# A change to a kernel

A Trainium2 kernel in raw Bass. Each change is traced through the code before it is run; then its result is given, and at the end why.

## The inputs

From the reference program:

~~~python
D_MODEL = 1024
BATCH = 1
SEQ = 2048
DEPTH = 1
HEAD_DIM = 64
RET_WIDTH = D_MODEL // 4
RET_HEADS = RET_WIDTH // HEAD_DIM
RET_CHUNK = 128
CONV_WIDTH = D_MODEL // 4
CONV_K = 3
NSA_WIDTH = D_MODEL // 2
NSA_HEADS = NSA_WIDTH // HEAD_DIM
NSA_KV_GROUPS = 2
NSA_HPG = NSA_HEADS // NSA_KV_GROUPS
NSA_KV_WIDTH = NSA_KV_GROUPS * HEAD_DIM
CMP_LEN = 32
CMP_STRIDE = 16
SLC_LEN = 64
SLC_TOPK = 8
SLC_QBLOCK = 32
WIN_LEN = 256
WIN_QBLOCK = 128
MIX_WIDTH = RET_WIDTH + CONV_WIDTH + NSA_WIDTH
D_FF = 4 * D_MODEL
XPOS_BASE = 10000.0
EPS = 1e-6
NEG_INF = -1e30
FORCE_BONUS = 1e4
IN_WIDTHS = (RET_WIDTH,) * 4 + (CONV_WIDTH,) * 3 + (NSA_WIDTH,) + (NSA_KV_WIDTH,) * 6 + (3 * NSA_HEADS,)
IN_WIDTH = sum(IN_WIDTHS)
kernel_name = 'hybrid_retnet_shortconv_nsa_block'
_drawn_inputs = setup_inputs
def setup_inputs(seed: int = 0) -> dict:
    key = jax.random.key(seed)
    ks = jax.random.split(key, 18)
    f32 = jnp.float32
    def nrm(k, shape, scale):
        return jax.random.normal(k, shape, f32) * scale
    return {
        'x': nrm(ks[0], (BATCH, SEQ, D_MODEL), 1.0),
        'norm_mix': 1.0 + nrm(ks[1], (DEPTH, D_MODEL), 0.05),
        'w_in': nrm(ks[2], (DEPTH, D_MODEL, IN_WIDTH), D_MODEL ** -0.5),
        'conv_w': nrm(ks[3], (DEPTH, CONV_K, CONV_WIDTH), CONV_K ** -0.5),
        'nsa_q_norm': 1.0 + nrm(ks[4], (DEPTH, HEAD_DIM), 0.05),
        'nsa_k_norm': 1.0 + nrm(ks[5], (DEPTH, HEAD_DIM), 0.05),
        'cmp_pe_k': nrm(ks[6], (DEPTH, CMP_LEN, HEAD_DIM), 0.1),
        'cmp_w1_k': nrm(ks[7], (DEPTH, CMP_LEN * HEAD_DIM, HEAD_DIM), (CMP_LEN * HEAD_DIM) ** -0.5),
        'cmp_w2_k': nrm(ks[8], (DEPTH, HEAD_DIM, HEAD_DIM), HEAD_DIM ** -0.5),
        'cmp_pe_v': nrm(ks[9], (DEPTH, CMP_LEN, HEAD_DIM), 0.1),
        'cmp_w1_v': nrm(ks[10], (DEPTH, CMP_LEN * HEAD_DIM, HEAD_DIM), (CMP_LEN * HEAD_DIM) ** -0.5),
        'cmp_w2_v': nrm(ks[11], (DEPTH, HEAD_DIM, HEAD_DIM), HEAD_DIM ** -0.5),
        'w_out': nrm(ks[12], (DEPTH, MIX_WIDTH, D_MODEL), MIX_WIDTH ** -0.5),
        'norm_mlp': 1.0 + nrm(ks[13], (DEPTH, D_MODEL), 0.05),
        'w_up': nrm(ks[14], (DEPTH, D_MODEL, D_FF), D_MODEL ** -0.5),
        'w_down': nrm(ks[15], (DEPTH, D_FF, D_MODEL), D_FF ** -0.5),
    }
def setup_inputs(seed=0):
    import zlib
    import numpy as np
    out = dict(_drawn_inputs(seed))
    spreads = {}
    factors = {'nsa_q_norm': 8.0, 'nsa_k_norm': 8.0, 'cmp_pe_k': 8.0, 'cmp_pe_v': 3.375}
    for name, (base, spread) in spreads.items():
        noise = np.random.default_rng([zlib.crc32(name.encode()), seed]).standard_normal(out[name].shape)
        drawn = base * np.exp(spread * noise) if base else spread * noise
        out[name] = jnp.asarray(drawn.astype(out[name].dtype))
    for name, factor in factors.items():
        out[name] = (out[name] * factor).astype(out[name].dtype)
    return out
~~~

## The kernel

This version passes the check below. Parts that the changes do not touch are left out, as marked.

~~~python
from contextlib import ExitStack
import numpy as np
import concourse.bass as bass
from concourse import mybir
ALU = mybir.AluOpType
ACT = mybir.ActivationFunctionType
F32 = mybir.dt.float32
F32R = mybir.dt.float32r
BF16 = mybir.dt.bfloat16
AX_X = mybir.AxisListType.X
P = 128
BANK = 512
EPS = 1e-6
class Space:
    def __init__(self, nc, stack, phase):
        self.nc, self.stack, self.phase = nc, stack, phase
    def sb(self, name, shape, dt=F32):
        return self.stack.enter_context(self.nc.sbuf_tensor(f"{self.phase}_{name}", shape, dt))
    def ps(self, name, shape, dt=F32):
        return self.stack.enter_context(self.nc.psum_tensor(f"{self.phase}_{name}", shape, dt))
    def sem(self, name):
        return self.stack.enter_context(self.nc.semaphore(f"{self.phase}_{name}"))
    def sems(self, name, n):
        return [self.sem(f"{name}{i}") for i in range(n)]
def projection_phase(nc, x, norm_mix, w_in, identity, z):
    S, D = x.shape
    N = w_in.shape[1]
    KT = D // P
    HALVES = 2
    TT = S // P // HALVES
    NB = 9
    BW = N // NB
    RING = 3
    GB = D // BANK
    ZR = 4
    XR = 4
# ... lines 37 to 40 left out
        ident = m.sb("ident", [P, P])
        gain = m.sb("gain", [P, D])
        neg_half = m.sb("neg_half", [P, 1])
        xt = m.sb("x_tile", [P, XR, D])
        xn = m.sb("x_normed", [P, 2, D])
        squares = m.sb("squares", [P, 2, D], BF16)
        sum_sq = m.sb("sum_sq", [P, 2])
        mean_sq = m.sb("mean_sq", [P, 2])
        rstd = m.sb("rstd", [P, 2])
        h_hi = m.sb("hT_hi", [P, KT, TT * P], F32R)
        h_lo = m.sb("hT_lo", [P, KT, TT * P], F32R)
        w_raw = m.sb("w_raw", [P, RING, KT, BW])
        w_hi = m.sb("w_hi", [P, RING, KT, BW], F32R)
        w_lo = m.sb("w_lo", [P, RING, KT, BW], F32R)
        z_out = m.sb("z_out", [P, ZR, BW])
        tp = [m.ps(f"transposed{i}", [P, BANK]) for i in range(2 * GB)]
        acc = [m.ps(f"acc{i}", [P, BANK]) for i in range(ZR)]
        const_in = m.sem("const_in")
        const_set = m.sem("const_set")
        x_in = m.sems("x_in", XR)
        squared = m.sem("squared")
        mean_done = m.sem("mean_done")
        rstd_done = m.sem("rstd_done")
        normed = m.sem("normed")
        transposed = m.sem("transposed")
        hi_done = m.sem("hi_done")
        lo_done = m.sem("lo_done")
        w_loaded = m.sems("w_loaded", RING)
        w_hi_done = m.sem("w_hi_done")
        w_lo_done = m.sem("w_lo_done")
        product = m.sem("product")
# ... lines 72 to 74 left out
        block = stack.enter_context(nc.Block())
# ... lines 76 to 80 left out
            def load_w(n, u, col):
                if not isinstance(n, int) or n >= RING:
                    sp.wait_ge(w_lo_done, n - RING + 1)
                sp.dma_start(w_raw[:, u, :, :], w_view[:, :, bass.ds(col, BW)]).then_inc(w_loaded[u], 16)
# ... lines 85 to 114 left out
            def load_x(n):
                if n < HALVES * TT:
                    if n >= XR:
                        act.wait_ge(normed, n - XR + 1)
                    act.dma_start(xt[:, n % XR, :], x[n * P:(n + 1) * P, :]).then_inc(x_in[n % XR], 16)
            def square(n):
                act.wait_ge(x_in[n % XR], 16 * (n // XR + 1))
                if n >= 2:
                    act.wait_ge(mean_done, n - 1)
                nc.scalar.activation(squares[:, n % 2, :], xt[:, n % XR, :], ACT.Square,
                                     accum_out=sum_sq[:, n % 2:n % 2 + 1]).then_inc(squared, 1)
            def high(n):
                act.wait_ge(transposed, n + 1)
                c = n % TT * P
                for g in range(GB):
                    copy = nc.scalar.copy(h_hi[:, 4 * g:4 * g + 4, c:c + P],
                                          tp[n % 2 * GB + g][:, :].rearrange("p (k c) -> p k c", c=P))
                copy.then_inc(hi_done, 1)
# ... lines 133 to 194 left out
            def norm(n):
                b = n % 2
                dve.wait_ge(rstd_done, n + 1)
                if n >= 2:
                    dve.wait_ge(transposed, n - 1)
                nc.vector.scalar_tensor_tensor(
                    out=xn[:, b, :], in0=xt[:, n % XR, :], scalar=rstd[:, b:b + 1], in1=gain[:, :],
                    op0=ALU.mult, op1=ALU.mult).then_inc(normed, 1)
            def low(n):
                dve.wait_ge(hi_done, n + 1)
                c = n % TT * P
                for g in range(GB):
                    sub = nc.vector.tensor_tensor(
                        h_lo[:, 4 * g:4 * g + 4, c:c + P],
                        tp[n % 2 * GB + g][:, :].rearrange("p (k c) -> p k c", c=P),
                        h_hi[:, 4 * g:4 * g + 4, c:c + P].bitcast(F32), ALU.subtract)
                sub.then_inc(lo_done, 1)
# ... lines 212 to 241 left out
            def multiply(n, u, t):
                if t == 0:
                    pe.wait_ge(w_lo_done, n + 1)
                s = t % ZR
                pe.wait_ge(copied, n * TT + (t + 1))
                rows = slice(t * P, (t + 1) * P)
                for k in range(KT):
                    for a, w in ((h_hi, w_hi), (h_lo, w_hi), (h_hi, w_lo)):
                        mm = nc.tensor.matmul(acc[s][:, 0:BW], a[:, k, rows], w[:, u, k, :],
                                              start=k == 0 and a is h_hi and w is w_hi,
                                              stop=k == KT - 1 and w is w_lo)
                mm.then_inc(product, 1)
            def transpose(n):
                pe.wait_ge(normed, n + 1)
                if n >= 2:
                    pe.wait_ge(lo_done, n - 1)
                for k in range(KT):
                    mm = nc.tensor.transpose(tp[n % 2 * GB + k // 4][:, k % 4 * P:k % 4 * P + P],
                                             xn[:, n % 2, k * P:(k + 1) * P], ident[:, :])
                mm.then_inc(transposed, 1)
# ... lines 262 to 293 left out
GROUPS = 2
HPG = 4
NSA_HEADS = GROUPS * HPG
STRIDE, CMP_LEN, SLC_LEN, TOPK = 16, 32, 64, 8
# ... lines 298 to 303 left out
WR = WIN_TILES + 1
QR = 3
# ... lines 306 to 310 left out
        self.ident = m.sb("ident", [P, P])
# ... lines 312 to 330 left out
    S = z.shape[0]
    NT = S // P
# ... lines 333 to 337 left out
        ident = consts.ident
# ... lines 339 to 346 left out
        gain = consts.k_gains
# ... lines 348 to 354 left out
        rstd = m.sb("rstd", [P, GROUPS])
# ... lines 356 to 359 left out
        ident_in = m.sem("ident_in")
# ... lines 361 to 372 left out
        first = m.sem("first_product")
# ... lines 374 to 377 left out
        squares = m.sem("squares")
# ... lines 379 to 384 left out
        block = stack.enter_context(nc.Block())
# ... lines 386 to 555 left out
class Plan:
    def __init__(self, tiles):
        units = tiles * GROUPS
        first = self.front(0) + self.select(0) + self.front(1) + self.selected_maxima(0)
        self.steps = self.prep(0) + merge(first, self.prep(1))
        for u in range(units):
# ... lines 562 to 566 left out
            if u + 2 < units:
                pieces = self.prep(i + 2) if i + 2 < tiles else []
                half = len(pieces) // GROUPS
# ... lines 570 to 622 left out
def mixers_phase(nc, z, tables, consts, cmp_k, cmp_v, mixed_out):
    S = z.shape[0]
    NT = S // P
# ... lines 626 to 628 left out
    RW = RET_HEADS * HEAD
    CW = CC - CB_
    PR = 5
    SR = 4
    LOADS = 5
    with ExitStack() as stack:
        m = Space(nc, stack, "mix")
        ident, ident_bf, ones = consts.ident, consts.ident_bf, consts.ones
# ... lines 637 to 646 left out
        mixed = m.sb("mixed", [P, QR, 2 * RW + NSA_HEADS * HEAD])
# ... lines 648 to 665 left out
        rstd = m.sb("rstd", [P, NSA_HEADS + 2 * GROUPS])
# ... lines 667 to 699 left out
        squared = m.sem("squared")
# ... lines 701 to 704 left out
        normed = m.sem("normed")
# ... lines 706 to 733 left out
        block = stack.enter_context(nc.Block())
# ... lines 735 to 745 left out
        def _(sp):
# ... lines 747 to 776 left out
        def _(pool):
# ... lines 778 to 838 left out
        def _(act):
            for step in plan.steps:
                kind, u = step[0], step[1]
# ... lines 842 to 918 left out
                elif kind == "scores":
# ... lines 920 to 923 left out
                    if step[2] == CMP:
                        ins = nc.scalar.copy(probs[:, p % PR, :], score_ps[n % 2][:, :])
                    else:
                        ins = nc.scalar.activation(probs[:, p % PR, :], score_ps[n % 2][:, :], ACT.Exp)
                    ins.then_inc(score_read, 1)
        @block.vector
        def _(dve):
# ... lines 931 to 941 left out
            for step in plan.steps:
                kind, u = step[0], step[1]
                if kind == "prep":
# ... lines 945 to 977 left out
                    elif piece == "low":
# ... lines 979 to 982 left out
                        nc.vector.tensor_tensor(q_pack[:, :, HEAD:].bitcast(F32R), qn[:, :, :], q_pack[:, :, 0:HEAD],
                                                ALU.subtract).then_inc(packs_ready, 1)
                    elif piece == "read scores":
                        dve.wait_ge(prep_sum, fill_n(i, "scores") + 1)
                        nc.vector.tensor_tensor(ret_scores[:, :, :].rearrange("p h c -> p (h c)"),
                                                prep_ps[:, :], decay[:, :, :].rearrange("p h c -> p (h c)"),
                                                ALU.mult).then_inc(prep_read_dve, 1)
                    elif piece == "read output":
# ... lines 991 to 998 left out
                        nc.vector.tensor_tensor(state[:, :, :], state[:, :, :], bank[:, 1, :, :],
                                                ALU.add).then_inc(prep_read_dve, 1)
                    elif piece == "output sums":
                        dve.wait_ge(o_squared, i + 1)
                        nc.vector.tensor_reduce(o_ssq[:, :], o_sq[:, :, :], AX_X, ALU.add).then_inc(o_ssq_ready, 1)
                elif kind == "compressed":
# ... lines 1005 to 1009 left out
                    nc.vector.tensor_scalar(neg_max[:, CMP, :], top[:, CMP, :], MASKED / 10, -1.0,
                                            ALU.max, ALU.mult).then_inc(cmp_max_ready, 1)
# ... lines 1012 to 1031 left out
                elif kind == "post":
# ... lines 1033 to 1044 left out
                    if branch == CMP:
# ... lines 1046 to 1066 left out
                        nc.vector.tensor_scalar(selection[:, 64:64 + NBLK], chosen[:, :], -1e38, MASKED,
                                                ALU.is_gt, ALU.mult).then_inc(sel_ready, 1)
                        dve.wait_ge(sel_ready, u + 1)
                    else:
# ... lines 1071 to 1074 left out
                        nc.vector.tensor_tensor(weighted[:, :, :], out[:, :, 0:HEAD], bc(weight[:, :], HEAD),
                                                ALU.mult).then_inc(read, 1)
                        dve.wait_ge(read, count)
                        add = nc.vector.tensor_tensor(dst, dst, weighted[:, :, :], ALU.add)
                        if branch == SLC:
                            add.then_inc(nsa_mixed, 1)
# ... lines 1081 to 1084 left out
        def _(pe):
            pe.wait_ge(cleared, 1)
            for step in plan.steps:
                kind, u = step[0], step[1]
# ... lines 1089 to 1164 left out
                elif kind == "select":
                    pe.wait_ge(sel_ready, u + 1)
                    pe.wait_ge(front_read, 2 * u + 2)
                    nc.tensor.transpose(front_ps[:, BANK - P:], selection[:, :], ident[:, :]).then_inc(select_sum, 1)
# ... lines 1169 to 1176 left out
                elif kind == "scores":
# ... lines 1178 to 1182 left out
                    if branch == CMP:
# ... lines 1184 to 1187 left out
                        continue
                    pe.wait_ge(score_read, plan.scores_n[u, branch, "row"] + 1)
                    heads = slice(g * HPG, (g + 1) * HPG)
                    if branch == WIN:
                        ka, kb, cols, qa = ka_w, kb_w, slice(j % WR * P, (j % WR + 1) * P), qa_w
                        mask = {i: causal[:, :], i - 2: beyond[:, :]}.get(j)
                    else:
                        ka, kb, cols, qa = ka_s, kb_s, slice(j * P, (j + 1) * P), qa_s
                        mask = causal[:, :] if j == i else None
                    nc.tensor.matmul(bank[:, :], ka[0:MAX_ROW + 1, g, cols], qa[0:MAX_ROW + 1, qr, heads, :],
                                     start=True, stop=False)
                    mm = nc.tensor.matmul(bank[:, :], kb[:, g, cols], qb[:, qr, heads, :], start=False,
                                          stop=mask is None)
                    if mask is not None:
# ... lines 1202 to 1204 left out
                elif kind == "values":
# ... lines 1206 to 1229 left out
                elif kind == "turn":
                    branch = step[2]
                    pe.wait_ge(lift_done[branch], u + 1)
                    bank = selected_ps[u % 2] if branch == SLC else front_ps
                    for h in range(HPG):
                        mm = nc.tensor.transpose(bank[:, h * VROWS:(h + 1) * VROWS],
# ... lines 1236 to 1408 stand in the diff
    TT = T // P
    GROUPS = S // T
    FB = 2 * P
    FT = FB // P
    NB = FF // FB
    CB = D // BANK
# ... lines 1415 to 1422 stand in the diff
        y = m.sb("y", [P, 2, TT, D])
        xn = m.sb("x_normed", [P, TT, D])
        squares = m.sb("squares", [P, TT, D], BF16)
        sum_sq = m.sb("sum_sq", [P, TT])
        mean_sq = m.sb("mean_sq", [P, TT])
        rstd = m.sb("rstd", [P, TT])
        h_hi = m.sb("hT_hi", [P, KT, T], F32R)
        h_lo = m.sb("hT_lo", [P, KT, T], F32R)
        up_raw = m.sb("up_raw", [P, KT, FB])
        up_hi = m.sb("up_hi", [P, 2, KT, FB], F32R)
        up_lo = m.sb("up_lo", [P, 2, KT, FB], F32R)
        dn_raw = m.sb("down_raw", [P, FT, D])
        dn_hi = m.sb("down_hi", [P, 2, FT, D], F32R)
        dn_lo = m.sb("down_lo", [P, 2, FT, D], F32R)
        relu = m.sb("relu", [P, 2, T])
        f = m.sb("f", [P, 2, T])
        f_hi = m.sb("f_hi", [P, 2, FT, T], F32R)
        f_lo = m.sb("f_lo", [P, 2, FT, T], F32R)
        tp = [m.ps(f"transposed{i}", [P, BANK]) for i in range(GB)]
        up_ps = [m.ps(f"up{i}", [P, BANK]) for i in range(2)]
        acc = [m.ps(f"acc{i}", [P, BANK]) for i in range(AR)]
# ... lines 1444 to 1449 stand in the diff
        rstd_done = m.sem("rstd_done")
        normed = m.sem("normed")
        transposed = m.sem("transposed")
        hi_done = m.sem("hi_done")
        lo_done = m.sem("lo_done")
        up_loaded = m.sem("up_loaded")
        dn_loaded = m.sem("down_loaded")
        up_hi_done = m.sem("up_hi_done")
        dn_hi_done = m.sem("down_hi_done")
        up_lo_done = m.sem("up_lo_done")
        dn_lo_done = m.sem("down_lo_done")
        up_sum = m.sem("up_sum")
        relu_done = m.sem("relu_done")
        f_done = m.sem("f_done")
        f_hi_done = m.sem("f_hi_done")
        f_lo_done = m.sem("f_lo_done")
        dn_sum = m.sem("down_sum")
# ... lines 1467 to 1504 stand in the diff
        @block.gpsimd
        def _(pool):
            pool.sem_inc(up_lo_done, 1)
            pool.sem_inc(dn_lo_done, 1)
            nc.gpsimd.memset(neg_half[:, :], -0.5).then_inc(const_set, 1)
            pool.wait_ge(const_set, 1)
            def split_up(n, b):
                pool.wait_ge(up_hi_done, n + 1)
                nc.gpsimd.tensor_tensor(up_lo[:, b, :, :], up_raw[:, :, :], up_hi[:, b, :, :].bitcast(F32),
                                        ALU.subtract).then_inc(up_lo_done, 1)
            def split_down(n, b):
                pool.wait_ge(dn_hi_done, n + 1)
                nc.gpsimd.tensor_tensor(dn_lo[:, b, :, :], dn_raw[:, :, :], dn_hi[:, b, :, :].bitcast(F32),
                                        ALU.subtract).then_inc(dn_lo_done, 1)
            def root(g):
                if g >= 1:
                    pool.wait_ge(normed, g * TT)
                for t in range(TT):
                    pool.wait_ge(squared, g * TT + t + 1)
                    nc.gpsimd.tensor_scalar(mean_sq[:, t:t + 1], sum_sq[:, t:t + 1], 1.0 / D, EPS,
                                            ALU.mult, ALU.add).then_inc(mean_done, 1)
# ... lines 1526 to 1544 stand in the diff
                act.wait_ge(up_loaded, n * 16 + 16)
                act.wait_ge(up_sum, (n + 1) * FT)
                nc.scalar.copy(up_hi[:, b, :, :], up_raw[:, :, :]).then_inc(up_hi_done, 1)
            def split_down(n, b):
# ... lines 1549 to 1555 stand in the diff
                    act.wait_ge(f_done, k + 1)
                    nc.scalar.activation(relu[:, t % 2, :], up_ps[t % 2][:, :], ACT.Relu).then_inc(relu_done, 1)
                for t in range(FT):
# ... lines 1559 to 1607 stand in the diff
                for t in range(FT):
                    k = n * FT + t
                    dve.wait_ge(relu_done, k + 3)
                    dve.wait_ge(f_lo_done, k + 1)
                    nc.vector.tensor_tensor(f[:, t % 2, :], relu[:, t % 2, :], relu[:, t % 2, :],
                                            ALU.mult).then_inc(f_done, 1)
                for t in range(FT):
                    dve.wait_ge(f_hi_done, n * FT + (t + 1))
                    nc.vector.tensor_tensor(f_lo[:, b, t, :], f[:, t % 2, :], f_hi[:, b, t, :].bitcast(F32),
                                            ALU.subtract).then_inc(f_lo_done, 1)
            def add(n, yb, sums=range(SUMS)):
                for i in sums:
                    tt, c = divmod(i, CB)
                    cols = slice(c * BANK, (c + 1) * BANK)
                    dve.wait_ge(dn_sum, n * SUMS + (2 * SUMS + i + 1))
# ... lines 1623 to 1668 stand in the diff
                pe.wait_ge(up_lo_done, n + 2)
                for t in range(FT):
                    pe.wait_ge(relu_done, n * FT + (t + 1))
                    cols = slice(t * P, (t + 1) * P)
                    for k in range(KT):
                        for w, h in ((up_hi, h_hi), (up_lo, h_hi), (up_hi, h_lo)):
                            mm = nc.tensor.matmul(up_ps[t % 2][:, :], w[:, b, k, cols], h[:, k, :],
# ... lines 1676 to 1720 stand in the diff
    angle = (np.arange(S, dtype=f)[:, None] * inv_freq[None, :]).astype(f)
    cos, sin = np.cos(angle), np.sin(angle)
    rotation = np.stack([np.repeat(cos, 2, axis=1), np.stack([-sin, sin], axis=-1).reshape(S, HEAD)], axis=1)
    log_gamma = np.log(f(1) - f(2) ** (f(-5) - np.arange(RET_HEADS, dtype=f))).astype(f)
    idx = np.arange(P, dtype=f)
    rel = idx[None, :] - idx[:, None]
    scale = f(HEAD ** -0.5)
    decay = np.where(rel[:, None, :] >= 0, np.exp(log_gamma[None, :, None] * np.maximum(rel, 0)[:, None, :]), 0) * scale
    row_decay = np.stack([np.exp(log_gamma[None, :] * (idx[:, None] + 1)),
                          np.exp(log_gamma[None, :] * (P - 1 - idx[:, None])) * scale,
                          np.broadcast_to(np.exp(log_gamma * P)[None, :], (P, RET_HEADS))], axis=1)
    windows = (S - CMP_LEN) // STRIDE + 1
    blocks = S // SLC_LEN
# ... lines 1734 to 1737 left out
    t_blk = (np.arange(S) // SLC_LEN)[:, None]
# ... lines 1739 to 1741 left out
    selection = np.stack([1e4 * forced, eligible, eligible - 1], axis=1)
    block_rows = (np.arange(S)[None, :] // SLC_LEN == np.arange(blocks)[:, None])
    tables = {"identity": np.eye(P), "rotation": rotation, "decay": decay, "row_decay": row_decay,
              "overlap": overlap, "selection": selection, "block_rows": block_rows}
    return {name: np.ascontiguousarray(t, dtype=f) for name, t in tables.items()}
def build_layer(nc, a, out):
    _, S, D = a["x"].shape
    N = a["w_in"].shape[2]
# ... lines 1750 to 1756 stand in the diff
        m = Space(nc, stack, "keys")
        cmp_k = m.sb("cmp_k", [P, GROUPS, P])
        cmp_v = m.sb("cmp_v", [P, GROUPS, HEAD + S // SLC_LEN])
        consts = Constants(m, S, CC - CB_)
        compress_phase(nc, z, [(a["cmp_pe_k"][0], a["cmp_w1_k"][0], a["cmp_w2_k"][0]),
# ... lines 1762 to 1769 stand in the diff
    nc = bacc.Bacc("TRN2", target_bir_lowering=False, num_devices=1)
    assert inputs["x"].shape[0] == 1 and inputs["w_in"].shape[0] == 1
    arrays = {name: np.ascontiguousarray(value) for name, value in inputs.items()}
    arrays.update(shape_tables(*arrays["x"].shape[1:]))
    aps = {name: nc.dram_tensor(f"in_{name}", a.shape, mybir.dt.from_np(a.dtype), kind="ExternalInput").ap()
           for name, a in arrays.items()}
    out = nc.dram_tensor("result", arrays["x"].shape, F32, kind="ExternalOutput").ap()
# ... lines 1777 to 1779 left out
~~~

## The check

Each version is built for the chip and then run in the instruction-level simulator with its race detector on. The run must end, and the outputs must be finite and agree with the reference within bounds. A version can fail by a data race, a semaphore race, a deadlock, NaN or inf, wrong values, a read of memory that it has not written, or a refusal by the build. The simulator fills memory that was never written with NaN and refuses most reads of bytes that still belong to an earlier tile. The race detector takes semaphore waits and drains, with what follows from them, as order. Queue order serves between TensorE's matmuls and transposes, except in the row-tile case below; on another engine it does not order a compute instruction's write after an earlier compute instruction's read, whatever the distance. It also counts as data races, when nothing orders them, two engines on one PSUM bank and 32-partition quadrant, reads included; two matmuls from different row tiles of one tiling mode into one bank and quadrant; and two Pool instructions in which different Q7 cores both read or both write the same 16 partitions, the cores being counted from each operand's start partition. A wait on an engine's compute instruction covers its earlier compute instructions. Most reads of SBUF or PSUM bytes last written under another tensor's name are refused, padding included.

## Change 1, to the kernel above

~~~diff
--- before.py
+++ after.py
@@ -1236,173 +1236,8 @@
                                                  lifted[branch][0:VROWS, h * P:(h + 1) * P],
                                                  ident[0:VROWS, 0:VROWS])
                     mm.then_inc(turn_sum[branch], 1)
-def output_phase(nc, mixed, x, w_out, identity, x2):
+def tail_phase(nc, mixed, x, w_out, norm_mlp, w_up, w_down, identity, out):
     S, D = x.shape
-    M = mixed.shape[1]
-    KT = M // P
-    NT = S // P
-    CB = D // BANK
-    GB = M // BANK
-    with ExitStack() as stack:
-        m = Space(nc, stack, "out")
-        ident = m.sb("ident", [P, P])
-        w_raw = m.sb("w_raw", [P, KT, D])
-        w_hi = m.sb("w_hi", [P, KT, D], F32R)
-        w_lo = m.sb("w_lo", [P, KT, D], F32R)
-        mt = m.sb("mixed", [P, 2, M])
-        xt = m.sb("x", [P, 2, D])
-        t_hi = m.sb("mixedT_hi", [P, 2, KT, P], F32R)
-        t_lo = m.sb("mixedT_lo", [P, 2, KT, P], F32R)
-        tp = [m.ps(f"transposed{i}", [P, BANK]) for i in range(2 * GB)]
-        acc = [m.ps(f"acc{i}", [P, BANK]) for i in range(2 * CB)]
-        ident_in = m.sem("ident_in")
-        w_loaded = m.sems("w_loaded", KT)
-        w_hi_done = m.sem("w_hi_done")
-        w_lo_even = m.sem("w_lo_even")
-        w_lo_odd = m.sem("w_lo_odd")
-        mixed_in = m.sems("mixed_in", 2)
-        x_in = m.sems("x_in", 2)
-        transposed = m.sem("transposed")
-        hi_done = m.sem("hi_done")
-        lo_done = m.sem("lo_done")
-        product = m.sem("product")
-        added = m.sem("added")
-        stored = m.sems("stored", 2)
-        block = stack.enter_context(nc.Block())
-        @block.sync
-        def _(sp):
-            def load_w(k):
-                sp.dma_start(w_raw[:, k, :], w_out[k * P:(k + 1) * P, :]).then_inc(w_loaded[k], 16)
-            sp.dma_start(ident[:, :], identity).then_inc(ident_in, 16)
-            for k in range(2):
-                load_w(k)
-            sp.dma_start(mt[:, 0, :], mixed[0:P, :]).then_inc(mixed_in[0], 16)
-            for k in range(2, KT):
-                load_w(k)
-            for b in range(2):
-                sp.sem_inc(stored[b], 16)
-            def load_mixed(i, b):
-                sp.wait_ge(transposed, i + (b + 1))
-                sp.dma_start(mt[:, b, :], mixed[bass.ds((i + b) * P, P), :]).then_inc(mixed_in[b], 16)
-            def load_x(i, b):
-                sp.wait_ge(stored[b], i * 8 + 16)
-                sp.dma_start(xt[:, b, :], x[bass.ds((i + b) * P, P), :]).then_inc(x_in[b], 16)
-            load_x(0, 0)
-            load_mixed(0, 1)
-            load_x(0, 1)
-            with sp.Fori(0, NT // 2 - 1) as r:
-                for b in range(2):
-                    load_mixed(r * 2 + 2, b)
-                    load_x(r * 2 + 2, b)
-        @block.gpsimd
-        def _(pool):
-            for k in range(0, KT, 2):
-                pool.wait_ge(w_hi_done, k + 1)
-                nc.gpsimd.tensor_tensor(w_lo[:, k, :], w_raw[:, k, :], w_hi[:, k, :].bitcast(F32),
-                                        ALU.subtract).then_inc(w_lo_even, 1)
-        @block.scalar
-        def _(act):
-            def weights_high(k):
-                act.wait_ge(w_loaded[k], 16)
-                nc.scalar.copy(w_hi[:, k, :], w_raw[:, k, :]).then_inc(w_hi_done, 1)
-            act.sem_inc(hi_done, 2)
-            def high(i, b):
-                act.wait_ge(transposed, i + (b + 3))
-                act.wait_ge(product, i + (b + 1))
-                for q in range(GB):
-                    copy = nc.scalar.copy(t_hi[:, b, 4 * q:4 * q + 4, :],
-                                          tp[b * GB + q][:, :].rearrange("p (k c) -> p k c", c=P))
-                copy.then_inc(hi_done, 1)
-            def store(i, b):
-                act.wait_ge(added, i + (b + 3))
-                act.dma_start(x2[bass.ds((i + b) * P, P), :], xt[:, b, :]).then_inc(stored[b], 16)
-            weights_high(0)
-            weights_high(1)
-            high(0, 0)
-            for k in range(2, KT):
-                weights_high(k)
-            with act.Fori(0, NT // 2 - 1) as r:
-                high(r * 2, 1)
-                store(r * 2, 0)
-                high(r * 2 + 2, 0)
-                store(r * 2, 1)
-            high(NT - 2, 1)
-            store(NT - 2, 0)
-            store(NT - 2, 1)
-            for b in range(2):
-                act.wait_ge(stored[b], 16 * (NT // 2 + 1))
-        @block.vector
-        def _(dve):
-            def low(i, b):
-                dve.wait_ge(hi_done, i + (b + 3))
-                for q in range(GB):
-                    sub = nc.vector.tensor_tensor(t_lo[:, b, 4 * q:4 * q + 4, :],
-                                                  tp[b * GB + q][:, :].rearrange("p (k c) -> p k c", c=P),
-                                                  t_hi[:, b, 4 * q:4 * q + 4, :].bitcast(F32), ALU.subtract)
-                sub.then_inc(lo_done, 1)
-            def add(i, b):
-                dve.wait_ge(product, i + (b + 3))
-                dve.wait_ge(x_in[b], i * 8 + 16)
-                for c in range(CB):
-                    cols = slice(c * BANK, (c + 1) * BANK)
-                    ins = nc.vector.tensor_tensor(xt[:, b, cols], xt[:, b, cols], acc[b * CB + c][:, :], ALU.add)
-                ins.then_inc(added, 1)
-            dve.sem_inc(lo_done, 2)
-            dve.sem_inc(added, 2)
-            for k in range(1, KT, 2):
-                dve.wait_ge(w_hi_done, k + 1)
-                nc.vector.tensor_tensor(w_lo[:, k, :], w_raw[:, k, :], w_hi[:, k, :].bitcast(F32),
-                                        ALU.subtract).then_inc(w_lo_odd, 1)
-                if k == 1:
-                    low(0, 0)
-            with dve.Fori(0, NT - 2, 2) as i:
-                low(i, 1)
-                add(i, 0)
-                low(i + 2, 0)
-                add(i, 1)
-            low(NT - 2, 1)
-            add(NT - 2, 0)
-            add(NT - 2, 1)
-        @block.tensor
-        def _(pe):
-            def transpose(i, b):
-                pe.wait_ge(mixed_in[b], i * 8 + 16)
-                pe.wait_ge(lo_done, i + (b + 1))
-                for k in range(KT):
-                    mm = nc.tensor.transpose(tp[b * GB + k // 4][:, k % 4 * P:k % 4 * P + P],
-                                             mt[:, b, k * P:(k + 1) * P], ident[:, :])
-                mm.then_inc(transposed, 1)
-            def multiply(i, b, order=[(c, k) for c in range(CB) for k in range(KT)]):
-                pe.wait_ge(lo_done, i + (b + 3))
-                pe.wait_ge(added, i + (b + 1))
-                for c, k in order:
-                    if order is by_weights and c == 0:
-                        pe.wait_ge((w_lo_even, w_lo_odd)[k % 2], k // 2 + 1)
-                    for a, w in ((t_hi, w_hi), (t_lo, w_hi), (t_hi, w_lo)):
-                        mm = nc.tensor.matmul(acc[b * CB + c][:, :], a[:, b, k, :],
-                                              w[:, k, c * BANK:(c + 1) * BANK],
-                                              start=k == 0 and a is t_hi and w is w_hi,
-                                              stop=k == KT - 1 and w is w_lo)
-                mm.then_inc(product, 1)
-            pe.wait_ge(ident_in, 16)
-            pe.sem_inc(transposed, 2)
-            pe.sem_inc(product, 2)
-            transpose(0, 0)
-            by_weights = [(c, k) for k in range(KT) for c in range(CB)]
-            multiply(0, 0, by_weights)
-            transpose(0, 1)
-            transpose(2, 0)
-            multiply(0, 1)
-            with pe.Fori(2, NT - 2, 2) as i:
-                transpose(i, 1)
-                multiply(i, 0)
-                transpose(i + 2, 0)
-                multiply(i, 1)
-            transpose(NT - 2, 1)
-            multiply(NT - 2, 0)
-            multiply(NT - 2, 1)
-def mlp_phase(nc, x2, norm_mlp, w_up, w_down, identity, out):
-    S, D = x2.shape
     FF = w_up.shape[1]
     KT = D // P
     T = BANK
@@ -1415,8 +1250,15 @@
     GB = D // BANK
     SUMS = TT * CB
     AR = 4
+    OB = w_out.shape[0] // FB
+    STEP = NB + OB
+    assert w_out.shape[0] == D and OB == 4 and NB % 2 == 0
+    def mixing(g, j):
+        return j if g == 0 else STEP * (g - 1) + OB + NB - 1 + j
+    def falling(g, c):
+        return STEP * g + OB + c if c < NB - 1 or g == GROUPS - 1 else STEP * (g + 1) + OB - 1
     with ExitStack() as stack:
-        m = Space(nc, stack, "mlp")
+        m = Space(nc, stack, "tail")
         ident = m.sb("ident", [P, P])
         gain = m.sb("gain", [P, D])
         neg_half = m.sb("neg_half", [P, 1])
@@ -1444,6 +1286,7 @@
         const_in = m.sem("const_in")
         const_set = m.sem("const_set")
         y_in = m.sems("y_in", 2)
+        mixed_in = m.sem("mixed_in")
         y_out = m.sems("y_out", 2)
         squared = m.sem("squared")
         mean_done = m.sem("mean_done")
@@ -1467,38 +1310,61 @@
         added = m.sem("added")
         up_view = w_up.rearrange("(k p) f -> p k f", p=P)
         dn_view = w_down.rearrange("(k p) n -> p k n", p=P)
+        out_view = w_out.rearrange("(k p) n -> p k n", p=P)
         block = stack.enter_context(nc.Block())
         @block.sync
         def _(sp):
             def load_y(g):
                 b = g % 2
                 sp.wait_ge(y_out[b], 16 * (g // 2 + 1))
-                sp.dma_start(y[:, b, :, :], x2[g * T:(g + 1) * T, :].rearrange("(t p) d -> p t d", p=P))\
+                sp.dma_start(y[:, b, :, :], x[g * T:(g + 1) * T, :].rearrange("(t p) d -> p t d", p=P))\
                     .then_inc(y_in[b], 16)
+            def load_mixed(g):
+                if g >= 1:
+                    sp.wait_ge(transposed, 2 * TT * g)
+                sp.dma_start(xn[:, :, :], mixed[g * T:(g + 1) * T, :].rearrange("(t p) d -> p t d", p=P))\
+                    .then_inc(mixed_in, 16)
             def store_y(g):
-                sp.wait_ge(added, (g + 1) * NB * SUMS + AR)
+                sp.wait_ge(added, (falling(g, NB - 1) + 1) * SUMS + AR)
                 sp.dma_start(out[g * T:(g + 1) * T, :].rearrange("(t p) d -> p t d", p=P), y[:, g % 2, :, :])\
                     .then_inc(y_out[g % 2], 16)
+            def load_up(n, c):
+                sp.wait_ge(up_lo_done, n + 1)
+                sp.dma_start(up_raw[:, :, :], up_view[:, :, bass.ds(c * FB, FB)]).then_inc(up_loaded, 16)
+            def load_down(n, c, view=dn_view):
+                sp.wait_ge(dn_lo_done, n + 1)
+                sp.dma_start(dn_raw[:, :, :], view[:, bass.ds(c * FT, FT), :]).then_inc(dn_loaded, 16)
             AHEAD = 3
+            load_mixed(0)
             sp.dma_start(ident[:, :], identity).then_inc(const_in, 16)
-            sp.dma_start(gain[:, :], norm_mlp.partition_broadcast(P)).then_inc(const_in, 16)
+            load_down(0, 0, out_view)
             for b in range(2):
                 sp.sem_inc(y_out[b], 16)
             load_y(0)
-            def load_w(n, c):
-                sp.wait_ge(up_lo_done, n + 1)
-                sp.dma_start(up_raw[:, :, :], up_view[:, :, bass.ds(c * FB, FB)]).then_inc(up_loaded, 16)
-                sp.wait_ge(dn_lo_done, n + 1)
-                sp.dma_start(dn_raw[:, :, :], dn_view[:, bass.ds(c * FT, FT), :]).then_inc(dn_loaded, 16)
+            sp.dma_start(gain[:, :], norm_mlp.partition_broadcast(P)).then_inc(const_in, 16)
+            load_up(0, 0)
+            for j in range(1, OB):
+                load_down(j, j, out_view)
             for g in range(GROUPS):
-                for c in range(AHEAD):
-                    load_w(g * NB + c, c)
+                load_down(falling(g, 0), 0)
+                for c in range(1, AHEAD):
+                    load_up(g * NB + c, c)
+                    load_down(falling(g, c), c)
                 if g > 0:
                     store_y(g - 1)
                 if g + 1 < GROUPS:
                     load_y(g + 1)
-                with sp.Fori(0, NB - AHEAD) as r:
-                    load_w(r + (g * NB + AHEAD), r + AHEAD)
+                    load_mixed(g + 1)
+                with sp.Fori(0, NB - 1 - AHEAD) as r:
+                    load_up(r + (g * NB + AHEAD), r + AHEAD)
+                    load_down(r + (falling(g, 0) + AHEAD), r + AHEAD)
+                load_up(g * NB + NB - 1, NB - 1)
+                if g + 1 < GROUPS:
+                    load_down(mixing(g + 1, 0), 0, out_view)
+                    load_up((g + 1) * NB, 0)
+                    for j in range(1, OB):
+                        load_down(mixing(g + 1, j), j, out_view)
+                load_down(falling(g, NB - 1), NB - 1)
             store_y(GROUPS - 1)
             sp.wait_ge(y_out[0], 16 * (GROUPS // 2 + 1))
             sp.wait_ge(y_out[1], 16 * (GROUPS // 2 + 1))
@@ -1526,19 +1392,26 @@
                     pool.wait_ge(mean_done, g * TT + t + 1)
                     nc.gpsimd.tensor_tensor(rstd[:, t:t + 1], mean_sq[:, t:t + 1], neg_half[:, :],
                                             ALU.pow).then_inc(rstd_done, 1)
+            split_down(0, 0)
+            split_up(0, 0)
+            for j in range(1, OB):
+                split_down(j, j % 2)
             root(0)
             for g in range(GROUPS):
                 with pool.Fori(0, NB - 2, 2) as c:
                     for b in range(2):
-                        split_up(c + (g * NB + b), b)
-                        split_down(c + (g * NB + b), b)
-                n = (g + 1) * NB - 2
-                split_up(n, 0)
-                split_down(n, 0)
+                        split_down(c + (falling(g, 0) + b), b)
+                        split_up(c + (g * NB + b + 1), 1 - b)
+                split_down(falling(g, NB - 2), 0)
+                split_up(g * NB + NB - 1, 1)
+                if g + 1 < GROUPS:
+                    split_down(mixing(g + 1, 0), 1)
+                    split_up((g + 1) * NB, 0)
+                    for j in range(1, OB):
+                        split_down(mixing(g + 1, j), (j + 1) % 2)
+                split_down(falling(g, NB - 1), 1)
                 if g + 1 < GROUPS:
                     root(g + 1)
-                split_up(n + 1, 1)
-                split_down(n + 1, 1)
         @block.scalar
         def _(act):
             def split_up(n, b):
@@ -1549,7 +1422,7 @@
                 act.wait_ge(dn_loaded, n * 16 + 16)
                 act.wait_ge(dn_sum, (n + 1) * SUMS)
                 nc.scalar.copy(dn_hi[:, b, :, :], dn_raw[:, :, :]).then_inc(dn_hi_done, 1)
-            def relu_and_hi(n, b):
+            def relu_and_hi(n, before, b):
                 for t in range(FT):
                     k = n * FT + t
                     act.wait_ge(up_sum, k + (2 * FT + 1))
@@ -1559,49 +1432,66 @@
                     k = n * FT + t
                     act.wait_ge(f_done, k + 3)
                     if t == 0:
-                        act.wait_ge(dn_sum, (n + 1) * SUMS)
+                        act.wait_ge(dn_sum, before * SUMS + 2 * SUMS)
                     nc.scalar.copy(f_hi[:, b, t, :], f[:, t % 2, :]).then_inc(f_hi_done, 1)
             act.sem_inc(up_sum, 2 * FT)
             act.sem_inc(dn_sum, 2 * SUMS)
-            def square(g):
-                act.wait_ge(y_in[g % 2], 16 * (g // 2 + 1))
+            def square(g, t):
+                act.wait_ge(added, mixing(g, OB - 1) * SUMS + AR + (t + 1) * CB)
                 if g >= 1:
                     act.wait_ge(mean_done, g * TT)
-                for t in range(TT):
-                    nc.scalar.activation(squares[:, t, :], y[:, g % 2, t, :], ACT.Square,
-                                         accum_out=sum_sq[:, t:t + 1]).then_inc(squared, 1)
-            def high(g, t):
-                act.wait_ge(transposed, g * TT + t + 1)
+                nc.scalar.activation(squares[:, t, :], y[:, g % 2, t, :], ACT.Square,
+                                     accum_out=sum_sq[:, t:t + 1]).then_inc(squared, 1)
+            def high(n, t):
+                act.wait_ge(transposed, n * TT + t + 1)
                 for q in range(GB):
                     copy = nc.scalar.copy(h_hi[:, 4 * q:4 * q + 4, t * P:(t + 1) * P],
                                           tp[q][:, :].rearrange("p (k c) -> p k c", c=P))
                 copy.then_inc(hi_done, 1)
-            square(0)
+            high(0, 0)
+            high(0, 1)
+            split_down(0, 0)
+            high(0, 2)
+            high(0, 3)
             split_up(0, 0)
+            for j in range(1, OB):
+                split_down(j, j % 2)
             for t in range(TT):
-                high(0, t)
-            split_down(0, 0)
+                square(0, t)
+            high(1, 0)
+            high(1, 1)
+            split_down(falling(0, 0), 0)
+            high(1, 2)
+            high(1, 3)
             for g in range(GROUPS):
                 with act.Fori(0, NB - 2, 2) as c:
                     for b in range(2):
                         n = c + (g * NB + b)
                         split_up(n + 1, 1 - b)
-                        relu_and_hi(n, b)
-                        split_down(n + 1, 1 - b)
+                        relu_and_hi(n, c + (falling(g, 0) + b - 1), b)
+                        split_down(c + (falling(g, 0) + b + 1), 1 - b)
                 n = (g + 1) * NB - 2
-                if g + 1 < GROUPS:
-                    square(g + 1)
                 split_up(n + 1, 1)
-                relu_and_hi(n, 0)
-                split_down(n + 1, 1)
-                relu_and_hi(n + 1, 1)
-                if g + 1 < GROUPS:
-                    split_up(n + 2, 0)
-                    high(g + 1, 0)
-                    high(g + 1, 1)
-                    split_down(n + 2, 0)
-                    high(g + 1, 2)
-                    high(g + 1, 3)
+                relu_and_hi(n, falling(g, NB - 4) + 1, 0)
+                if g + 1 == GROUPS:
+                    split_down(falling(g, NB - 1), 1)
+                    relu_and_hi(n + 1, falling(g, NB - 3) + 1, 1)
+                    continue
+                split_down(mixing(g + 1, 0), 1)
+                relu_and_hi(n + 1, falling(g, NB - 3) + 1, 1)
+                split_up(n + 2, 0)
+                for t in range(TT):
+                    high(2 * (g + 1), t)
+                for j in range(1, OB):
+                    split_down(mixing(g + 1, j), (j + 1) % 2)
+                split_down(falling(g, NB - 1), 1)
+                for t in range(TT):
+                    square(g + 1, t)
+                high(2 * (g + 1) + 1, 0)
+                high(2 * (g + 1) + 1, 1)
+                split_down(falling(g + 1, 0), 0)
+                high(2 * (g + 1) + 1, 2)
+                high(2 * (g + 1) + 1, 3)
         @block.vector
         def _(dve):
             def square_and_lo(n, b):
@@ -1623,46 +1513,61 @@
                     dve.wait_ge(added, n * SUMS + (i + 1))
                     nc.vector.tensor_tensor(y[:, yb, tt, cols], acc[i % AR][:, :], y[:, yb, tt, cols],
                                             ALU.add).then_inc(added, 1)
+            def of_tile(t):
+                return range(t * CB, (t + 1) * CB)
             dve.sem_inc(f_done, 2)
             dve.sem_inc(relu_done, 2)
             dve.sem_inc(f_lo_done, 2)
             dve.sem_inc(added, AR)
             dve.wait_ge(const_in, 32)
-            def norm(g):
-                if g >= 1:
-                    dve.wait_ge(transposed, g * TT)
-                for t in range(TT):
-                    dve.wait_ge(rstd_done, g * TT + t + 1)
-                    nc.vector.scalar_tensor_tensor(
-                        out=xn[:, t, :], in0=y[:, g % 2, t, :], scalar=rstd[:, t:t + 1],
-                        in1=gain[:, :], op0=ALU.mult, op1=ALU.mult).then_inc(normed, 1)
-            def low(g, t):
-                dve.wait_ge(hi_done, g * TT + t + 1)
+            def norm(g, t):
+                dve.wait_ge(transposed, 2 * TT * g + TT)
+                dve.wait_ge(rstd_done, g * TT + t + 1)
+                nc.vector.scalar_tensor_tensor(
+                    out=xn[:, t, :], in0=y[:, g % 2, t, :], scalar=rstd[:, t:t + 1],
+                    in1=gain[:, :], op0=ALU.mult, op1=ALU.mult).then_inc(normed, 1)
+            def low(n, t):
+                dve.wait_ge(hi_done, n * TT + t + 1)
                 for q in range(GB):
                     part = h_hi[:, 4 * q:4 * q + 4, t * P:(t + 1) * P]
                     sub = nc.vector.tensor_tensor(h_lo[:, 4 * q:4 * q + 4, t * P:(t + 1) * P],
                                                   tp[q][:, :].rearrange("p (k c) -> p k c", c=P),
                                                   part.bitcast(F32), ALU.subtract)
                 sub.then_inc(lo_done, 1)
-            norm(0)
+            def mix_and_norm(g, n):
+                yb = g % 2
+                dve.wait_ge(y_in[yb], 16 * (g // 2 + 1))
+                for j in range(OB - 1):
+                    add(mixing(g, j), yb)
+                last = mixing(g, OB - 1)
+                add(last, yb, range(0, 3 * CB))
+                norm(g, 0)
+                add(last, yb, of_tile(3))
+                norm(g, 1)
+                for t in range(TT):
+                    low(2 * g + 1, t)
+                    if n is not None:
+                        add(n, 1 - yb, of_tile(t))
+                    if t + 2 < TT:
+                        norm(g, t + 2)
             for t in range(TT):
                 low(0, t)
+            mix_and_norm(0, None)
             for g in range(GROUPS):
                 square_and_lo(g * NB, 0)
                 with dve.Fori(0, NB - 2, 2) as c:
                     for b in range(2):
-                        n = c + (g * NB + b)
-                        square_and_lo(n + 1, 1 - b)
-                        add(n, g % 2)
-                n = (g + 1) * NB - 2
-                if g + 1 < GROUPS:
-                    norm(g + 1)
-                square_and_lo(n + 1, 1)
+                        square_and_lo(c + (g * NB + b + 1), 1 - b)
+                        add(c + (falling(g, 0) + b), g % 2)
+                square_and_lo((g + 1) * NB - 1, 1)
+                if g + 1 == GROUPS:
+                    add(falling(g, NB - 2), g % 2)
+                    add(falling(g, NB - 1), g % 2)
+                    continue
                 for t in range(TT):
-                    if g + 1 < GROUPS:
-                        low(g + 1, t)
-                    half = t % 2
-                    add(n + t // 2, g % 2, range(half * SUMS // 2, (half + 1) * SUMS // 2))
+                    low(2 * (g + 1), t)
+                    add(falling(g, NB - 2), g % 2, of_tile(t))
+                mix_and_norm(g + 1, falling(g, NB - 1))
         @block.tensor
         def _(pe):
             def up(n, b):
@@ -1676,45 +1581,66 @@
                                                   start=k == 0 and w is up_hi and h is h_hi,
                                                   stop=k == KT - 1 and h is h_lo)
                     mm.then_inc(up_sum, 1)
-            def transpose(g, t):
-                pe.wait_ge(normed, g * TT + t + 1)
-                if g * TT + t >= 1:
-                    pe.wait_ge(lo_done, g * TT + t)
+            def transpose(n, t):
+                if n % 2:
+                    pe.wait_ge(normed, n // 2 * TT + t + 1)
+                else:
+                    pe.wait_ge(mixed_in, 16 * (n // 2 + 1))
+                if n * TT + t >= 1:
+                    pe.wait_ge(lo_done, n * TT + t)
                 for k in range(KT):
                     mm = nc.tensor.transpose(tp[k // 4][:, k % 4 * P:k % 4 * P + P],
                                              xn[:, t, k * P:(k + 1) * P], ident[:, :])
                 mm.then_inc(transposed, 1)
-            def down(n, b, sums=range(SUMS)):
+            def products(n, b, hi, lo, first, sums):
                 pe.wait_ge(dn_lo_done, n + 2)
-                pe.wait_ge(f_lo_done, n * FT + (FT + 2))
                 for i in sums:
                     tt, c = divmod(i, CB)
                     pe.wait_ge(added, n * SUMS + (i + 1))
                     for k in range(FT):
-                        for a, w in ((f_hi, dn_hi), (f_lo, dn_hi), (f_hi, dn_lo)):
-                            mm = nc.tensor.matmul(acc[i % AR][:, :], a[:, b, k, tt * P:(tt + 1) * P],
+                        for a, w in ((hi, dn_hi), (lo, dn_hi), (hi, dn_lo)):
+                            mm = nc.tensor.matmul(acc[i % AR][:, :], a[:, first + k, tt * P:(tt + 1) * P],
                                                   w[:, b, k, c * BANK:(c + 1) * BANK],
-                                                  start=k == 0 and a is f_hi and w is dn_hi,
+                                                  start=k == 0 and a is hi and w is dn_hi,
                                                   stop=k == FT - 1 and w is dn_lo)
                     mm.then_inc(dn_sum, 1)
-            pe.wait_ge(const_in, 32)
+            def down(n, c, b, sums=range(SUMS)):
+                pe.wait_ge(f_lo_done, c * FT + (FT + 2))
+                products(n, b, f_hi[:, b, :, :], f_lo[:, b, :, :], 0, sums)
+            def mix(g, j):
+                if j == 0:
+                    pe.wait_ge(lo_done, 2 * TT * g + TT)
+                n = mixing(g, j)
+                products(n, n % 2, h_hi, h_lo, j * FT, range(SUMS))
+            pe.wait_ge(const_in, 16)
             for t in range(TT):
                 transpose(0, t)
+            for j in range(OB):
+                mix(0, j)
+            for t in range(TT):
+                transpose(1, t)
             for g in range(GROUPS):
-                pe.wait_ge(lo_done, (g + 1) * TT)
+                pe.wait_ge(lo_done, (2 * g + 2) * TT)
                 up(g * NB, 0)
                 with pe.Fori(0, NB - 2, 2) as c:
                     for b in range(2):
                         n = c + (g * NB + b)
                         up(n + 1, 1 - b)
-                        down(n, b)
+                        down(c + (falling(g, 0) + b), n, b)
                 n = (g + 1) * NB - 2
                 up(n + 1, 1)
+                if g + 1 == GROUPS:
+                    down(falling(g, NB - 2), n, 0)
+                    down(falling(g, NB - 1), n + 1, 1)
+                    continue
                 for t in range(TT):
-                    if g + 1 < GROUPS:
-                        transpose(g + 1, t)
-                    half = t % 2
-                    down(n + t // 2, t // 2, range(half * SUMS // 2, (half + 1) * SUMS // 2))
+                    transpose(2 * (g + 1), t)
+                    down(falling(g, NB - 2), n, 0, range(t * CB, (t + 1) * CB))
+                for j in range(OB):
+                    mix(g + 1, j)
+                for t in range(TT):
+                    transpose(2 * (g + 1) + 1, t)
+                    down(falling(g, NB - 1), n + 1, 1, range(t * CB, (t + 1) * CB))
 def shape_tables(S, D):
     f = np.float32
     inv_freq = (f(1) / (f(10000) ** np.linspace(0, 1, HEAD // 2, dtype=f))).astype(f)
@@ -1750,7 +1676,6 @@
     x = a["x"][0]
     z = nc.dram_tensor("z_scratch", (S, N), F32, kind="Internal").ap()
     mixed = nc.dram_tensor("mixed_scratch", (S, a["w_out"].shape[1]), F32, kind="Internal").ap()
-    x2 = nc.dram_tensor("x2_scratch", (S, D), F32, kind="Internal").ap()
     ident = a["identity"]
     projection_phase(nc, x, a["norm_mix"][0], a["w_in"][0], ident, z)
     with ExitStack() as stack:
@@ -1762,8 +1687,7 @@
                                (a["cmp_pe_v"][0], a["cmp_w1_v"][0], a["cmp_w2_v"][0])],
                        a["conv_w"][0], a["nsa_q_norm"][0], a["nsa_k_norm"][0], a, consts, cmp_k, cmp_v)
         mixers_phase(nc, z, a, consts, cmp_k, cmp_v, mixed)
-    output_phase(nc, mixed, x, a["w_out"][0], ident, x2)
-    mlp_phase(nc, x2, a["norm_mlp"][0], a["w_up"][0], a["w_down"][0], ident, out[0])
+    tail_phase(nc, mixed, x, a["w_out"][0], a["norm_mlp"][0], a["w_up"][0], a["w_down"][0], ident, out[0])
 def kernel(**inputs):
     import concourse.bacc as bacc
     from concourse.bass_utils import run_bass_kernel_spmd
~~~

### Trace

1. The diff, in order.
 - `output_phase` goes, with its own `ident_in`. `tail_phase` takes `mixed`, `x` and `w_out`.
 - `OB`, `STEP`, `mixing` and `falling` are new, and so is semaphore `mixed_in`.
 - SP: `load_mixed` into `xn`, `load_y` from `x`, split `load_up`/`load_down`, `gain` moved later, and a new load order.
 - Pool: new order of splits.
 - Act: `relu_and_hi` takes `before`; `square` is per tile; `high` is numbered by pass.
 - DVE: `norm` is per tile; `mix_and_norm` is new.
 - PE: `transpose` by pass, `products`, `mix`, and `pe.wait_ge(const_in, 16)` in place of 32.
 - The `x2_scratch` tensor is dropped.

2. Numbers. D = 1024, S = 2048, T = 512, TT = 4, GROUPS = 4, FB = 256, FT = 2, NB = 16, CB = 2, SUMS = 8, AR = 4, OB = 4, STEP = 20. `mixing(0,j)` is 0..3. `falling(0,c)` is 4..18 for c < 15, then `falling(0,15)` = 23. `mixing(1,j)` is 19..22, and `falling(1,0)` = 24. Every down slot is numbered once, without a gap. In the last group `falling(3,15)` = 60+4+15 = 79, and `store_y(3)` waits for 80·8+4, which is all the adds.

3. Do the two-slot weight buffers keep parity? `falling(g,c)` has the parity of c, which is the `b` passed. `mixing(1,j)` = 19+j uses `(j + 1) % 2`, and PE uses `n % 2`. Slot 23 uses buffer 1. They match on Act, Pool and PE.

4. Load order for down weights: SP issues 0, 1, 2, 3, 4, 5, 6, the loop from 7 to 18, then 19..22, then 23, then 24. Act and Pool split in the same order. `load_down(n)` waits `dn_lo_done >= n + 1`, with one pre-increment, so slot n-1 is split before `dn_raw` is refilled. Thus `dn_loaded` never has two DMAs in flight. The same holds for `up_loaded`: 0, 1, 2, loop 3..14, 15, 16.

5. Is `xn` reused safely? `load_mixed(1)` waits `transposed >= 8`, both passes of group 0. `norm(0,t)` waits `transposed >= 4`, so the mixed rows were read before DVE overwrites them. For g = 1, `norm` waits 12, three passes. `mixed_in` has one DMA outstanding at a time. Ordered.

6. Does the opening deadlock? PE transposes pass 0; Act runs `high(0,0)`, `high(0,1)`, `split_down(0,0)`, `high(0,2)`, `high(0,3)`. DVE runs `low(0,t)`. `mix(0,0)` waits `lo_done >= 4` and `dn_lo_done >= 2`, which Pool reaches after `split_down(0,0)`. Act's slot 2 waits `dn_sum >= 24`, which is 16 seeded plus product 0. `square(0,t)` waits `added >= 28 + 2(t+1)`: 30, 32 and 34 come from the first six sums of slot 3, and 36 from the last two. `norm(0,0)` runs after six sums and needs only `rstd_done >= 1`. In `root` the `mean_done` wait sits in the same per-tile loop as the `squared` wait, so one square suffices. It moves.

7. Middle trips of `relu_and_hi`: c = 2, b = 0 gives n = 2, `before` = 5, so `dn_sum >= 56`, products 0..4 done; `f_hi` buffer 0 was last read by slot 4. For n = 14, `before` = 17 covers slot 16; for n = 15, 18 covers slot 17; for n = 16, 23 covers slot 18. Each covers the earlier reader.

8. Group seam: is `h_hi` overwritten early? `high(2,t)` follows `relu_and_hi(15)`, which waited for the last up product of the group. `high(3,t)` waits for a transpose issued after `mix(1,3)` on PE, and matmuls complete in program order. `split_down(24,0)` waits `dn_sum >= 200`, products through 22, the last user of buffer 0. DVE adds slot 22 wholly, then slot 23 by tile, in the order of `added`, and PE produces in that order. `y` of the old group is the other half of `y`. No cycle shows here.

9. Now the constants. SP issues `sp.dma_start(ident[:, :], identity).then_inc(const_in, 16)`, then `load_down(0, 0, out_view)`, `load_y(0)`, and `sp.dma_start(gain[:, :], ...).then_inc(const_in, 16)`. PE opens with `pe.wait_ge(const_in, 16)` and then transposes with `ident`. Can `gain`'s increments help meet 16?

10. What separates the two DMAs? `load_down(0)` waits `dn_lo_done >= 1`, which Pool seeds with `pool.sem_inc(dn_lo_done, 1)`. `load_y(0)` waits `y_out[0] >= 16`, seeded by SP itself. Neither wait depends on `ident` having landed. So both DMAs can be in flight on `const_in` together.

11. Does issue order settle it? The Trainium skill's page "DMA: Bandwidth & Descriptors" says that a DMA's increments come from up to 16 engines that finish independently, that completion is not FIFO per issuing engine, and that two DMAs in flight on one semaphore can fill each other's count. So 16 can be reached by some of `ident`'s increments and some of `gain`'s, with part of `ident` still unwritten.

12. Does another PE wait cover `ident`? The first `transpose(0,0)` waits only `mixed_in >= 16`, a DMA on another semaphore issued before `ident`; it says nothing of `ident`. The removed `output_phase` had a separate `ident_in`, and the old MLP wait was for 32, both DMAs in full. DVE still waits for 32, so `gain` itself is safe. This suspicion stays open and is the fault.

13. Remaining places. The PSUM banks are unchanged in count, and `acc`, `tp` and `up_ps` are separate banks. `y_in` and `y_out` are one per half: `load_y(2)` waits `y_out[0] >= 32`, after `store_y(0)`. SBUF shows no new tensors. All operands are of forms the phase already used.

14. Weighing. The arithmetic of slots, parities and seeds holds. The wait at 16 on a semaphore with two unordered +16 DMAs is there on every schedule, and comes at the first PE instruction. It is a wait that different increments can meet. A data race on `ident` is the consequence, but the ambiguous wait is what is met first. The forecast is a semaphore race on `const_in`.

Verdict before the run: it fails with a semaphore race (chance of passing: 8 in 100).

### Result

The version failed with a semaphore race.

~~~text
SemaphoreRace: PE (I-20049) waits for semaphore $194 tail_const_in >= 16, which can be met by SP (I-17290) (incremented it to 16) and also by SP (I-17297) (incremented it to 32): on hardware the wait may pass after either.
~~~

## Trying a fix

Steps 9 to 12 found this: PE (I-20049) waits `tail_const_in >= 16`; SP's `ident` DMA (I-17290, to 16) and likely `gain` DMA (I-17297, to 32) can each meet it. Giving `ident` its own semaphore keeps the early transposes; waiting for 32 would undo that.

~~~diff
--- before.py
+++ after.py
@@ -1287,4 +1287,5 @@
         const_set = m.sem("const_set")
         y_in = m.sems("y_in", 2)
+        ident_in = m.sem("ident_in")
         mixed_in = m.sem("mixed_in")
         y_out = m.sems("y_out", 2)
@@ -1337,5 +1338,5 @@
             AHEAD = 3
             load_mixed(0)
-            sp.dma_start(ident[:, :], identity).then_inc(const_in, 16)
+            sp.dma_start(ident[:, :], identity).then_inc(ident_in, 16)
             load_down(0, 0, out_view)
             for b in range(2):
@@ -1520,5 +1521,5 @@
             dve.sem_inc(f_lo_done, 2)
             dve.sem_inc(added, AR)
-            dve.wait_ge(const_in, 32)
+            dve.wait_ge(const_in, 16)
             def norm(g, t):
                 dve.wait_ge(transposed, 2 * TT * g + TT)
@@ -1613,5 +1614,5 @@
                 n = mixing(g, j)
                 products(n, n % 2, h_hi, h_lo, j * FT, range(SUMS))
-            pe.wait_ge(const_in, 16)
+            pe.wait_ge(ident_in, 16)
             for t in range(TT):
                 transpose(0, t)
~~~

Each semaphore now has one DMA of 16: PE's wait on `ident_in` means all of `ident`, and DVE's wait on `const_in` means all of `gain`. DVE reads no `ident`, so lowering its count from 32 loses nothing and avoids a deadlock. The patch takes one more semaphore and no SBUF. The main risk is a second fault that the early stop hid, though the slot counts, buffer parities and waits at the group seam recount correctly. A pass is likely. Chance of passing: 88 in 100.

The patched version passed the check.

The run confirms that the split closes the race and that no second fault showed; the patched version was not run on a chip. The patch cures the fault: PE waits for `ident` alone and DVE for `gain` alone. It gives up nothing but one more semaphore and keeps the early transposes. The hunks form one split and were not tested apart. The printed lines show no other place to mend.

## Why change 1 failed

The rule: a wait for less than the total of a semaphore that several DMAs increment is ambiguous when a DMA increment that it does not count is ordered neither after the wait nor after the increments that it counts. The increments of `gain` were ordered after neither. The race message reports such a wait, and the Trainium skill's page "DMA: Bandwidth & Descriptors" says that two DMAs in flight on one semaphore can fill each other's count. Before the change, `output_phase` had its own `ident_in`, and the MLP phase waited for the full total.

A chip can be harmed: by that skill page DMA engines finish independently, so transposes could read an `ident` still partly unwritten (not run).

The trace in hindsight. The forecast was right, by the right cause; steps 9 to 12 decided it. One side statement is false. Step 6 says `norm(0,0)` "needs only `rstd_done >= 1`"; `norm` also has `dve.wait_ge(transposed, 2 * TT * g + TT)`, here `transposed >= 4`, as step 5 had said. It is met by then, so the progress argument stands. The patched version leaves the new order, slots and parities as they were, and its pass settles in the simulator the doubts of steps 3 to 8 about deadlock and reuse.

To carry over. When a wait stands below the total of a semaphore that several DMAs increment, check that each DMA that the wait does not count is ordered after the wait or after the increments that it counts; issue order on one queue gives neither.
